# A change to a kernel

A Trainium2 kernel in raw Bass. Each change is traced through the code before it is run; then its result is given, and at the end why.

## The inputs

From the reference program:

~~~python
D_MODEL = 1024
BATCH = 1
SEQ = 256
DEPTH = 2
DEC_BATCH = 1
DEC_SEQ = 2048
PAST_LEN = 128
GRID_W = 64
HEAD_DIM = 64
NORM_EPS = 1e-6
MLSTM_HEADS = 4
MLSTM_W = MLSTM_HEADS * HEAD_DIM
MLSTM_CHUNK = 128
CONV_K = 3
FGATE_BIAS = 3.0
GQA_Q_HEADS = 6
GQA_KV_HEADS = 2
GQA_W = GQA_Q_HEADS * HEAD_DIM
GQA_KV_W = GQA_KV_HEADS * HEAD_DIM
AXIS_DIM = HEAD_DIM // 2
ROPE_THETA = 10000.0
Q_BLOCK = 128
DIL_PATTERNS = ((128, 1), (512, 4), (2048, 16))
DIL_HEADS_PER_GROUP = 2
DIL_HEADS = DIL_HEADS_PER_GROUP * len(DIL_PATTERNS)
DIL_W = DIL_HEADS * HEAD_DIM
MIX_W = MLSTM_W + GQA_W + DIL_W
IN_SPLITS = (MLSTM_W, MLSTM_W, MLSTM_W, MLSTM_W, 4 * MLSTM_HEADS, MLSTM_W,
             GQA_W, GQA_KV_W, GQA_KV_W, GQA_W,
             DIL_W, DIL_W, DIL_W, DIL_W)
IN_COLS = sum(IN_SPLITS)
kernel_name = 'hybrid_mlstm_gqa_dilated_encoder'
F32 = jnp.float32
_drawn_inputs = setup_inputs
def setup_inputs(seed: int = 0) -> dict:
    key = jax.random.key(seed)
    ks = jax.random.split(key, 12)
    nrm = lambda k, s: jax.random.normal(k, s, dtype=F32)
    gate_mask = jnp.asarray(np.repeat(np.array([0.0, 1.0, 0.0, 1.0], np.float32), MLSTM_HEADS))
    return {
        'x_prompt': nrm(ks[0], (BATCH, SEQ, D_MODEL)),
        'x_sample': nrm(ks[1], (DEC_BATCH, DEC_SEQ, D_MODEL)),
        'norm_pre': 1.0 + 0.02 * nrm(ks[2], (DEPTH, D_MODEL)),
        'w_in': nrm(ks[3], (DEPTH, D_MODEL, IN_COLS)) * D_MODEL ** -0.5,
        'mlstm_gate_bias': FGATE_BIAS * gate_mask + 0.1 * nrm(ks[4], (DEPTH, 4 * MLSTM_HEADS)),
        'mlstm_conv_w': nrm(ks[5], (DEPTH, CONV_K, 2 * MLSTM_W)) * CONV_K ** -0.5,
        'mlstm_conv_b': 0.02 * nrm(ks[6], (DEPTH, 2 * MLSTM_W)),
        'mlstm_out_gain': 1.0 + 0.02 * nrm(ks[7], (DEPTH, MLSTM_W)),
        'gqa_q_norm': 1.0 + 0.02 * nrm(ks[8], (DEPTH, HEAD_DIM)),
        'gqa_k_norm': 1.0 + 0.02 * nrm(ks[9], (DEPTH, HEAD_DIM)),
        'w_out': nrm(ks[10], (DEPTH, MIX_W, D_MODEL)) * MIX_W ** -0.5,
        'norm_post': 1.0 + 0.02 * nrm(ks[11], (DEPTH, D_MODEL)),
    }
def setup_inputs(seed=0):
    import zlib
    import numpy as np
    out = dict(_drawn_inputs(seed))
    spreads = {}
    factors = {'gqa_q_norm': 8.0, 'gqa_k_norm': 8.0}
    for name, (base, spread) in spreads.items():
        noise = np.random.default_rng([zlib.crc32(name.encode()), seed]).standard_normal(out[name].shape)
        drawn = base * np.exp(spread * noise) if base else spread * noise
        out[name] = jnp.asarray(drawn.astype(out[name].dtype))
    for name, factor in factors.items():
        out[name] = (out[name] * factor).astype(out[name].dtype)
    return out
~~~

## The kernel

This version passes the check below. Parts that the changes do not touch are left out, as marked.

~~~python
from contextlib import ExitStack
import numpy as np
import concourse.bass as bass
from concourse import mybir
F32 = mybir.dt.float32
F32R = mybir.dt.float32r
ALU = mybir.AluOpType
ACT = mybir.ActivationFunctionType
AX = mybir.AxisListType
P = 128
D_MODEL = 1024
KT = D_MODEL // P
# ... lines 13 to 17 left out
HD = 64
EPS = 1e-6
DMA = 16
CT_MQ, CT_MK, CT_MV = 0, 2, 4
CT_Z, CT_MO = 6, 14
CT_GQ, CT_GK, CT_GV = 16, 19, 20
CT_GATES = 21
CT_DILATED = 22
NCT = 31
CHUNK = 384
NCH = TOK // CHUNK
GQ_HEADS, KV_HEADS = 6, 2
GQ_PER_KV = GQ_HEADS // KV_HEADS
QC = 512
NQC = DEC_SEQ // QC
DIL = ((128, 1), (512, 4), (2048, 16))
NG = len(DIL)
SIDE = 64
PADTOK = SIDE + TOK + SIDE
MH = 4
GR = MH * NT
# ... lines 39 to 41 left out
        self.engine, self.sem, self.base, self.n = engine, sem, base, 0
# ... lines 43 to 52 left out
    before = sum(STORES[s][u] for s in steps[:steps.index(step)])
# ... lines 54 to 75 left out
def at(i, n=1):
    return bass.ds(i, n)
def bc_free(ap, n):
    return ap.unsqueeze(2).to_broadcast([*ap.shape, n])
def rows_of(dram, row0, nrows, col0, ncols):
    return dram[at(row0, nrows), at(col0, ncols)]
KW = P + 2 * SIDE
# ... lines 83 to 88 left out
def zeroed_at(i):
    return NPRE + 2 + i // NZERO * 18 + i % NZERO if i < NG * NZERO else NPRE + 72 + i % NZERO
def zero_regions(k, zeros):
    def halves(planes):
        for e in range(2):
            rows = slice((1 - e) * HD, (2 - e) * HD)
            yield (planes[e, rows, :].rearrange("d (n t) -> d n t", t=SIDE),
                   zeros[rows, :].unsqueeze(1).to_broadcast([HD, TOK // SIDE, SIDE]))
# ... lines 97 to 103 stand in the diff
ORDER = ([CT_DILATED + NG * kind + g for g in range(NG) for kind in range(3)] + list(range(CT_Z, CT_Z + 5))
         + ROTATED + [CT_GATES] + SMOOTHED + [CT_MV, CT_MV + 1, CT_GV] + list(range(CT_Z + 5, CT_Z + 10)))
NDIL = 3 * NG
DL_FIRST = 26
GATES_AT = ORDER.index(CT_GATES) * NCH + NCH + 3
ML_AT = 158
LEAD_AT = ML_AT + NT + 1
MAX_AT = LEAD_AT + 4
# ... lines 112 to 123 left out
def is_stored(s):
    return s >= NDIL * NCH and ORDER[s // NCH] not in ROTATED + SMOOTHED + TURNED
# ... lines 126 to 133 left out
def turned_raw(s):
    n = chunk_of(TURNED, s)
    return n if n is not None and ORDER[s // NCH] not in SMOOTHED else None
def turned_late(s):
    n = chunk_of(TURNED, s)
    return n if n is not None and ORDER[s // NCH] in SMOOTHED else None
def project(k, L, gate_cols, decay, zeros, ident, cols):
    nc = k.nc
    NBLK = NG * NT
    NL, NX, NTR, NML = 3, 4, 3, 3
    W = HD + 1
    NSTEP = 2 * NT
    PER = NT // NCH
    NSLOT = NCT * NCH
    NROT, NSM, NTURN = len(ROTATED) * NCH, len(SMOOTHED) * NCH, TM * NCH
    with ExitStack() as ctx:
        h_lo = sbuf(k, ctx, "h_lo", [P, KT, TOK], F32R)
        with ExitStack() as room:
            qk, mb = ([sbuf(k, room, f"ml_{x}{u}", z) for u in range(NML)] for x, z in (("qk", [P, 6, P]), ("mb", [P, MH, P])))
            kw, causal = (sbuf(k, room, "ml_" + x, z) for x, z in (("kw", [P, MH, HD]), ("causal", [P, 2, P])))
            ml_kv = [sbuf(k, room, f"ml_kv{u}", [P, 2 * MH, W]) for u in range(NML)]
            state, nd, ml_den = (pair(k, room, "ml_" + x, z) for x, z in (
                ("state", [P, 2, 2 * W]), ("nd", [P, MH, W]), ("den", [P, MH])))
# ... lines 157 to 176 left out
        with ExitStack() as rows_room:
            rows = [sbuf(k, rows_room, f"pn_x{u}", [P, D_MODEL]) for u in range(NX)]
# ... lines 179 to 200 left out
        ps_s = [psum(k, ctx, f"dl_ps_s{u}", [P, 2, KW]) for u in range(2)]
# ... lines 202 to 204 left out
        ps_i, ps_n, ps_c = [ps_o, ps_t[0][:].rearrange("p i c -> p (i c)")], ps_v[:].rearrange("p i c -> p (i c)"), ps_t[1][:].rearrange("p i c -> p (i c)")
# ... lines 206 to 221 left out
        loaded = [k.sem(f"dl_loaded{i}") for i in range(NL)]
# ... lines 223 to 233 left out
        y_stored = [k.sem(f"sm_stored{i}") for i in range(4)]
# ... lines 235 to 238 left out
        NA, NV = 14, 32
# ... lines 240 to 247 left out
        def blocks(s):
            j = s - DL_FIRST
            return [i if 0 <= i < NBLK else None for i in (j + 2, j + 1, j)]
# ... lines 251 to 254 left out
        def dilation(pos):
            ct = ORDER[pos] - CT_DILATED
            return divmod(ct, NG) if ct >= 0 else None
# ... lines 258 to 270 left out
        def raw(s):
            return ring[:, tokens(s)]
        def tokens(s):
            return slice(s % NCH * CHUNK, (s % NCH + 1) * CHUNK)
        def row_tokens(t):
            return slice(t * P, (t + 1) * P)
        def of_two(total, u):
            return len(range(u, total, 2))
        def past_transfers(engine, sems, total, each, n):
            if n > 0:
# ... lines 281 to 287 stand in the diff
        def past_first_room(engine):
            engine.wait_ge(stored[0], stored_before(NDIL + 1))
            past(engine, out_ok, NBLK, NBLK)
            for u in range(2):
                engine.wait_ge(dl_stored[u], (L + 1) * (NBLK // 2) * DMA)
        def past_second_room(engine):
            past(engine, lo_ok, NROT, NROT)
            for u in range(2):
                past_transfers(engine, rot_stored, NROT, 1, NROT - u)
        def past_third_room(engine):
            past(engine, tt_turned, NTURN, 2 * NCH)
            for i in range(4):
                engine.wait_ge(y_stored[i], y_stored_value(NSM - 4 + i))
# ... lines 301 to 306 left out
        def past_mlstm(engine):
            past(engine, mm_ok, NSTEP, NSTEP)
# ... lines 309 to 312 left out
        def past_ml_loaded(engine, m):
            past(engine, ml_loaded[m % NML], NSTEP // NML * 3 * DMA, (m // NML + 1) * 3 * DMA)
        def ml_beside(s):
            n = s - ML_AT
            return [m for m in (2 * n, 2 * n + 1) if -2 <= m < NSTEP]
        def gate(which, d, c):
            t = gate_cols[:, d * 4 + which, :].rearrange("p (h c) -> p h c", c=NT)
            return t[:, :, at(c)].rearrange("p h x -> p (h x)")
        def heads(ps):
            return ps[:, 0:MH * W].rearrange("p (h e) -> p h e", e=W)
# ... lines 323 to 327 left out
        def _(sp):
# ... lines 329 to 331 left out
            def load_rows(t):
                past(sp, h_turned, NT, t - NX + 1)
                sp.dma_start(rows[t % NX][:], k.a["y" if L else "x_all"][row_tokens(t), :]).then_inc(x_in[t % NX], DMA)
# ... lines 335 to 341 left out
            def store_columns(pos):
# ... lines 343 to 351 left out
                else:
                    for h in range(2):
                        rows = slice(h * HD, (h + 1) * HD)
                        sp.dma_start(k.a["dil_q"][g, h, rows], stage[u][rows, :]).then_inc(stored[u], DMA)
            def store_chunk(s):
# ... lines 357 to 361 left out
                sp.dma_start(k.a["proj"][ORDER[s // NCH]][:, tokens(s)], raw(s)).then_inc(stored[s % 2], DMA)
            def load_block(j):
# ... lines 364 to 373 left out
                sp.dma_start(q[i][:], k.a["dil_q"][g][:, :, n * P:(n + 1) * P].rearrange("h p t -> p h t")).then_inc(loaded[i], DMA)
                sp.dma_start(kv[i][:], k.a["dil_kv"][g][:, :, n * P:n * P + KW].rearrange("c p t -> p c t")).then_inc(loaded[i], DMA)
                sp.dma_start(dist[i][:], k.a["dil_dist"][g, n]).then_inc(loaded[i], DMA)
            def store_block(j):
                past(sp, out_ok, NBLK, j + 1)
                sp.dma_start(k.a["dil_out"][j // NT, (j % NT) * P:(j % NT + 1) * P, :],
                             out[j % 2][:].rearrange("p h e -> p (h e)")).then_inc(dl_stored[j % 2], DMA)
            def load_gates():
# ... lines 382 to 387 left out
                for d in range(2):
                    for t, r in ((gi, 0), (gf, MH)):
                        rows = k.a["proj"][CT_GATES, d * 2 * MH + r:d * 2 * MH + r + MH, :]
                        sp.dma_start(t[d][:], rows.rearrange("h (c l) -> (h c) l", l=P)).then_inc(g_in, DMA)
# ... lines 392 to 395 left out
            def load_ends():
                sp.wait_ge(hop, (L * 8 + 2) * DMA)
                for d in range(2):
                    sp.dma_start(m_in[d][:], k.a["gate_ends"][d].rearrange("(h c) x -> h c x", h=MH)).then_inc(hop, DMA)
            def store_stabilisers():
                sp.wait_ge(sv, L * NV + NV2)
                for d in range(2):
                    sp.dma_start(k.a["gate_m"][d].rearrange("(h c) -> h c", h=MH), m_out[d][:]).then_inc(hop, DMA)
# ... lines 404 to 412 left out
            def load_decays():
                sp.wait_ge(g_out, (L * 8 + 4) * DMA)
                for d in range(2):
                    for half in range(2):
                        dec_e = k.a["gate_dec"][d].rearrange("(r e c) -> e r c", e=2, c=NT)[half]
                        sp.dma_start(decay[half * HD:(half + 1) * HD, d], dec_e.partition_broadcast(HD)).then_inc(g_out, DMA)
            def load_trig(r, s):
# ... lines 420 to 423 left out
                sp.dma_start(trig[r % 2][:], k.a["trig"][:, :, tokens(s)].rearrange("x p t -> p x t")).then_inc(trig_in[r % 2], DMA)
            def swap_halves(r, s):
                past_evicted(sp, s)
                past(sp, add_ok, NROT, r - 1)
                for i in range(2):
                    sp.dma_start(swapped[r % 2][i:P:2, :], ring[1 - i:P:2, tokens(s)]).then_inc(sw_in[r % 2], DMA)
            def store_rotated(r, s):
                j = ORDER[s // NCH] - CT_GQ
                past(sp, lo_ok, NROT, r + 1)
                sp.dma_start(k.a["gqk"][:, j][:, :, tokens(s)].rearrange("x p t -> p x t"), parts[r % 2][:].bitcast(F32)
                             ).then_inc(rot_stored[r % 2], DMA)
# ... lines 435 to 446 stand in the diff
                past(sp, tt_ok, NTURN, n + 1)
                sp.dma_start(k.a["tokmaj"][tokens(s), col * P:(col + 1) * P].rearrange("(n p) c -> p n c", p=P),
                             t_out[n % 2][:]).then_inc(t_stored[n % 2], DMA)
            def load_step(m):
                (d, c), u = step(m), m % NML
                if m == 0:
                    past_fourth_room(sp)
# ... lines 454 to 456 left out
                past(sp, mm_ok, NSTEP, m - NML + 1)
                sp.dma_start(qk[u][:], k.a["mqk"][:, :, row_tokens(c)].rearrange("c p t -> p c t")).then_inc(ml_loaded[u], DMA)
                sp.dma_start(ml_kv[u][:, :, 0:HD],
                             k.a["tokmaj"][row_tokens(c), 0:2 * MH * HD].rearrange("t (h e) -> t h e", e=HD)).then_inc(ml_loaded[u], DMA)
                M_rows = k.a["gate_M"][d].rearrange("(h c) l -> c h l", c=NT)[at(c)].rearrange("c h l -> (c h) l")
                sp.dma_start(mb[u][:], M_rows.partition_broadcast(P)).then_inc(ml_loaded[u], DMA)
            def store_step(m):
                d, c = step(m)
                past(sp, h_out_ok, NSTEP, m + 1)
# ... lines 466 to 497 left out
            for s in range(NPRE, NSLOT + 1):
# ... lines 499 to 518 left out
                for m in ml_beside(s):
                    if 0 <= m - 1:
                        store_step(m - 1)
                    if 0 <= m < NSTEP - NML:
                        load_step(m + NML)
                if s == ML_AT + NT:
                    store_step(NSTEP - 1)
# ... lines 526 to 529 left out
                if chunk_of(ROTATED, s - 2) is not None:
                    load_trig(chunk_of(ROTATED, s - 2), s - 2)
                    swap_halves(chunk_of(ROTATED, s - 2), s - 2)
                if chunk_of(ROTATED, s - 6) is not None:
                    store_rotated(chunk_of(ROTATED, s - 6), s - 6)
                if chunk_of(SMOOTHED, s - 5) is not None:
                    store_smooth(chunk_of(SMOOTHED, s - 5), s - 5)
                late = turned_late(s - 6) if chunk_of(SMOOTHED, s - 6) is not None else None
                if late is not None:
                    store_turned(late, s - 6)
                if turned_raw(s - 3) is not None:
                    store_turned(turned_raw(s - 3), s - 3)
            for u in range(2):
                sp.wait_ge(stored[u], stored_value(L, "project", u, STORES["project"][u]))
                sp.wait_ge(dl_stored[u], (L + 1) * (NBLK // 2) * DMA)
                past_transfers(sp, rot_stored, NROT, 1, NROT - u)
                past_transfers(sp, t_stored, NTURN, 1, NTURN - u)
            for u in range(4):
                sp.wait_ge(y_stored[u], y_stored_value(NSM - 4 + u))
# ... lines 549 to 557 left out
        def _(pe):
            def chunk(s, rows_=range(KT)):
                pos, c = place(s)
                u, tok = pos % 2, slice(c * CHUNK, (c + 1) * CHUNK)
# ... lines 562 to 567 left out
                for t in rows_:
                    for i, (wt, ht) in enumerate(((w_hi, h_hi), (w_hi, h_lo), (w_lo, h_hi))):
                        mm = pe.matmul(acc[s % 2][:, 0:CHUNK], wt[u][:, t, :], ht[:, t, tok],
                                       start=(t == 0 and i == 0), stop=(t == KT - 1 and i == 2))
                if KT - 1 in rows_:
                    mm.then_inc(done, 1)
            def turn_rows(t):
                past(pe, h_ok, NT, t + 1)
                past(pe, hlo_ok, NT, t - NTR + 1)
                for j in range(KT):
                    mm = pe.transpose(tr[t % NTR][:, j, :], rows[t % NX][:, j * P:(j + 1) * P], ident)
# ... lines 579 to 590 stand in the diff
                mm.then_inc(vt_ok, 1)
            def turn(j):
                u = j % 2
                past(pe, p_ok, NBLK, j + 1)
                past(pe, pt_ok, NBLK, j - 1)
                for h in range(2):
                    for t in range(2):
                        mm = pe.transpose(ps_t[u][:, h * 2 + t, :], sb_[u][:, h, t * P:(t + 1) * P], ident)
                mm.then_inc(turned, 1)
            def weigh(j):
                u = j % 2
                past(pe, pt_ok, NBLK, j + 1)
                past(pe, vc_ok, NBLK, j + 1)
                past(pe, out_ok, NBLK, j)
                for h in range(2):
                    for t in range(2):
                        mm = pe.matmul(ps_o[:, h * HD:(h + 1) * HD], pt[:, h * 2 + t, :],
                                       v_t[:, place_of_values(j, t), h * HD:(h + 1) * HD], start=(t == 0), stop=(t == 1))
                mm.then_inc(pv_ok, 1)
            def turn_gates():
                past(pe, sv, NV, NV)
                for d in range(2):
                    for i, t in enumerate((a_, wi, em, kws)):
                        mm = pe.transpose(ps_g[d][:, i, 0:GR], t[d][:], ident[0:GR, 0:GR])
                    mm.then_inc(g_turned, 1)
            def sum_squares(r):
                if r == 0:
                    past(pe, fill_ok, NFILL, NFILL)
                    past(pe, bias_ok, NBLK, NBLK)
                past(pe, sq_ok, NROT, r + 1)
                past(pe, lnss_ok, NROT, r - 1)
                bank = ps_s[r % 2][:].rearrange("p h t -> p (h t)")[:, 0:CHUNK]
                pe.matmul(bank, blk[:], sq[r % 2][:], start=True, stop=True).then_inc(ss_ok, 1)
            def turn_chunk(n, source):
                if n == 0:
                    past(pe, pt_ok, NBLK, NBLK)
                past(pe, tt_ok, NTURN, n - 1)
                for i in range(CHUNK // P):
                    mm = pe.transpose(ps_t[n % 2][:, i, :], source[:, i * P:(i + 1) * P], ident)
                mm.then_inc(tt_turned, 1)
            def ml_scores(m):
                u = m % NML
                if m == 0:
# ... lines 634 to 642 stand in the diff
                if m == 0:
# ... lines 644 to 651 stand in the diff
                for pr in range(2):
                    both_ = slice(pr * 2, pr * 2 + 2)
                    mm = pe.matmul(ps_c[:, pr * 2 * W:(pr + 1) * 2 * W], kw[:, both_, :].rearrange("p e f -> p (e f)"),
                                   ml_kv[u][:, MH + pr * 2:MH + pr * 2 + 2, :].rearrange("p e f -> p (e f)"),
                                   start=True, stop=True)
                mm.then_inc(inc_ok, 1)
                past(pe, at_ok, NSTEP, m + 1)
                past(pe, nd_ok, NSTEP, m)
                for h in range(MH):
                    mm = pe.matmul(ps_n[:, h * W:(h + 1) * W], mb[u][:, h, :], ml_kv[u][:, MH + h, :], start=True, stop=True)
                mm.then_inc(mm_ok, 1)
            def max_product(m):
                if m == 0:
                    pe.wait_ge(kv_in, (L + 1) * 2 * DMA)
                    pe.wait_ge(q_in, (L * GQ_HEADS + 1) * 3 * DMA)
                    past(pe, at_ok, NSTEP, NSTEP)
                past(pe, max_read, NMAX, m - 1)
                pe.matmul(ps_s[m % 2][:].rearrange("p h t -> p (h t)"), q_hi2[:, m // 4 * P:(m // 4 + 1) * P],
                          k_both[:, SEQ + m % 4 * QC:SEQ + (m % 4 + 1) * QC], start=True, stop=True).then_inc(max_done, 1)
            def max_rows():
                past(pe, nmax_ga, NITEM, 1)
                for q_ in range(4):
                    mm = pe.matmul(ps_s[0][:].rearrange("p h t -> p (h t)")[0:2, q_ * P:(q_ + 1) * P], k_nmax[0][:, q_, :],
                                   ident_r[:], start=True, stop=True)
                mm.then_inc(row_done, 1)
# ... lines 677 to 679 left out
                more = list(range(PER * c + PER, min(PER * c + 2 * PER, NT)))
                for t in more[:1]:
                    turn_rows(t)
                chunk(2 * c)
                for t in more[1:]:
                    turn_rows(t)
                chunk(2 * c + 1)
            for s in range(NPRE, NSLOT):
# ... lines 688 to 705 stand in the diff
                    max_product(m)
                if s == MAX_AT + NMAX0 // MAXES:
                    max_rows()
                if chunk_of(ROTATED, s - 3) is not None:
                    sum_squares(chunk_of(ROTATED, s - 3))
                if turned_raw(s - 2) is not None:
                    past_evicted(pe, s - 2)
                    turn_chunk(turned_raw(s - 2), raw(s - 2))
                if turned_late(s - 5) is not None:
                    v = chunk_of(SMOOTHED, s - 5)
                    past(pe, smooth_ok, NSM, v + 1)
                    turn_chunk(turned_late(s - 5), y[v % 4])
        def past_chunk(engine, s):
            if is_stored(s):
                past_stored(engine, s)
            r, v, n = chunk_of(ROTATED, s), chunk_of(SMOOTHED, s), turned_raw(s)
            if r is not None:
# ... lines 723 to 725 left out
            if v is not None:
                past(engine, conv_ok, NSM, v + (2 if s % NCH + 1 < NCH else 1))
            if n is not None:
# ... lines 729 to 752 left out
        def _(act):
# ... lines 754 to 760 left out
            def root_mean_square(t):
                u, st = t % NX, Steps(act, stats, (L * NT + t) * 2)
                act.wait_ge(x_in[u], (L * len(range(u, NT, NX)) + t // NX + 1) * DMA)
                st.mark(nc.scalar.activation(h_lo[:, :, row_tokens(t)], rows[u][:].rearrange("p (j c) -> p j c", c=P), ACT.Square,
# ... lines 765 to 780 left out
            def copy_values(j):
                past(act, vt_ok, NBLK, j + 1)
                past(act, pv_ok, NBLK, j - 1)
# ... lines 784 to 786 left out
            def copy_turned(j):
                u = j % 2
                past(act, p_ok, NBLK, j + 1)
                past(act, lse_ok, NBLK, j - 1)
                nc.scalar.activation(lnd[u][:], den[u][:, 0:2], ACT.Ln).then_inc(ln_ok, 1)
                past(act, turned, NBLK, j + 1)
                past(act, pv_ok, NBLK, j)
# ... lines 794 to 827 left out
            def root(r):
                past(act, ss_ok, NROT, r + 1)
                past(act, lo_ok, NROT, r - 1)
                bank = ps_s[r % 2][:].rearrange("p h t -> p (h t)")[:, 0:CHUNK]
# ... lines 832 to 835 left out
                past(act, sum_ok, NROT, r + 1)
                past_transfers(act, rot_stored, NROT, 1, r - 1)
                nc.scalar.copy(parts[r % 2][:, 0, :], rs[r % 2][:]).then_inc(hi_ok, 1)
            def middle_tap(v, s):
                ct = ORDER[s // NCH]
                if v == 0:
                    act.wait_ge(const_in, consts_value(L, "project"))
                    past_second_room(act)
# ... lines 844 to 850 stand in the diff
                t = e[v % 2]
                past(act, conv_ok, NSM, v + 1)
                past(act, smooth_ok, NSM, v - 1)
                nc.scalar.activation(t[:], y[v % 4][:], ACT.Abs).then_inc(log_ok, 1)
                past(act, log_ok, NSM * 3, v * 3 + 1)
                nc.scalar.activation(t[:], t[:], ACT.Exp, scale=-1.0).then_inc(log_ok, 1)
                past(act, log_ok, NSM * 3, v * 3 + 2)
                nc.scalar.activation(t[:], t[:], ACT.Ln, bias=cols["one"]).then_inc(log_ok, 1)
# ... lines 859 to 861 left out
            def ml_weights(m):
                (d, c), u = step(m), m % NML
                past(act, arg_ok, NSTEP, m + 1)
                for h in range(MH):
                    ins = nc.scalar.activation(mb[u][:, h, :], mb[u][:, h, :], ACT.Exp, bias=gate_cols[:, d * 4, at(c + h * NT)])
# ... lines 867 to 873 left out
            def row():
                past(act, row_done, NITEM, 1)
                past(act, ga_fill_v, NFILLV_GA, 4)
                nc.scalar.copy(q_lom[HD:HD + 1, :], ps_s[0][:].rearrange("p h t -> p (h t)")[0:1, :]).then_inc(row_ok, 1)
# ... lines 878 to 882 left out
            act.dma_start(pre_gain[:], k.a["gain_pre"][at(L), :].partition_broadcast(P)).then_inc(gain_in, DMA)
# ... lines 884 to 903 left out
            for s in range(NPRE, NSLOT):
# ... lines 905 to 909 left out
                scored, turning, _ = blocks(s)
                if turning is not None:
# ... lines 912 to 943 left out
        def _(dve):
# ... lines 945 to 951 left out
            def scale_rows(t):
                u = t % NX
                past(dve, rstd_ok, NT, t + 1)
                nc.vector.scalar_tensor_tensor(out=rows[u][:], in0=rows[u][:], scalar=stat[u][:, 2:3], in1=pre_gain[:],
                                               op0=ALU.mult, op1=ALU.mult).then_inc(h_ok, 1)
# ... lines 957 to 972 left out
            def denominators(j):
                u = j % 2
                past(dve, ln_ok, NBLK, j + 1)
                past(dve, out_ok, NBLK, j - 1)
                nc.vector.reciprocal(den[u][:, 2:4], den[u][:, 0:2]).then_inc(chain, 1)
                past(dve, dl_stored[u], NBLK // 2 * DMA, j // 2 * DMA)
                lse = out[u][:, :, HD:HD + 1].rearrange("p h x -> p (h x)")
                nc.vector.tensor_tensor(lse, lnd[u][:], nmax[u][:], ALU.subtract).then_inc(lse_ok, 1)
            def output(j):
                u = j % 2
                past(dve, pv_ok, NBLK, j + 1)
                past(dve, lse_ok, NBLK, j + 1)
                past(dve, chain, NBLK, j + 1)
                nc.vector.tensor_tensor(out[u][:, :, 0:HD], ps_o[:, 0:2 * HD].rearrange("p (h e) -> p h e", e=HD),
                                        bc_free(den[u][:, 2:4], HD), ALU.mult).then_inc(out_ok, 1)
            def gate_sums():
# ... lines 989 to 1001 left out
                for d in range(2):
                    st.mark(nc.vector.tensor_tensor_scan(flow(b, d), flow(mn, d), zero[:], 0.0, ALU.add, ALU.add))
                st.join()
                for d in range(2):
                    st.mark(nc.vector.scalar_tensor_tensor(out=a_[d][:], in0=gi[d][:], scalar=bias[:, 2 * d:2 * d + 1],
                                                           in1=b[d][:], op0=ALU.add, op1=ALU.subtract))
# ... lines 1008 to 1014 left out
            def gate_stabilisers():
                st = gates
                dve.wait_ge(hop, (L * 8 + 4) * DMA)
                def run(d, out_, in_):
                    st.mark(nc.vector.tensor_tensor_scan(m_out[d][:, out_], m_in[d][:, in_, 0], m_in[d][:, in_, 1], 0.0,
                                                         ALU.max, ALU.add))
                run(0, slice(1, NTP), slice(0, NTP - 1))
                run(0, slice(NTP + 1, NT), slice(NTP, NT - 1))
                run(1, slice(0, NTP - 1), slice(1, NTP))
                run(1, slice(NT - 2, NTP - 1, -1), slice(NT - 1, NTP, -1))
# ... lines 1025 to 1027 left out
            def gate_maxima():
                st = gates
                dve.wait_ge(hop, (L + 1) * 8 * DMA)
                for d in range(2):
                    st.mark(nc.vector.tensor_tensor_scan(flow(M, d), flow(a_, d), zero[:], m_col[d][:, 0:1], ALU.max, ALU.add))
                st.join()
                for d in range(2):
                    st.mark(nc.vector.tensor_tensor(bm[d][:], b[d][:], M[d][:], ALU.add))
                    st.mark(nc.vector.tensor_scalar(n_end[d][:, 0:1], ends_of(M, d), -1.0, None, ALU.mult))
                for d in range(2):
                    st.mark(nc.vector.tensor_scalar(n_end[d][:, 1:2], ends_of(M, d), -1.0, None, ALU.mult))
            def gate_carries():
                st = gates
                dve.wait_ge(sa, L * NA + NA)
                for d in range(2):
                    st.mark(nc.vector.tensor_scalar(wi[d][:], wi[d][:], carries[:, d:d + 1], None, ALU.mult))
                    st.mark(nc.vector.tensor_scalar(dec[d][:], dec[d][:], carries[:, d:d + 1], None, ALU.mult))
                assert st.n == NV3, st.n
            def ml_start():
                past_fourth_room(dve)
                for d in range(2):
                    nc.vector.memset(state[d][:], 0.0).then_inc(ml_fill, 1)
                for u in range(NML):
                    nc.vector.memset(ml_kv[u][:, MH:, HD:W], 1.0).then_inc(ml_fill, 1)
                past(dve, ml_fill, 2 + NML, 2 + NML)
            def weigh_scores(m):
                u = m % NML
                past(dve, ml_w_ok, NSTEP, m + 1)
                past(dve, ml_s_ok, NSTEP, m + 1)
                nc.vector.tensor_tensor(mb[u][:], mb[u][:], ps_s[m % 2][:].rearrange("p h (x t) -> p (h x) t", t=P),
                                        ALU.mult).then_inc(at_ok, 1)
            def ml_outputs(m):
                d, c = step(m)
                st = Steps(dve, ml_chain, (L * NSTEP + m) * 4)
# ... lines 1062 to 1072 stand in the diff
                past(dve, nd_ok, NSTEP, m + 1)
                dcol = nd[d][:, :, HD:W].rearrange("p h x -> p (h x)")
                st.mark(nc.vector.scalar_tensor_tensor(out=ml_den[d][:], in0=dcol, scalar=-1.0, in1=dcol,
                                                       op0=ALU.mult, op1=ALU.max))
                st.join()
                st.mark(nc.vector.tensor_tensor(ml_den[d][:], ml_den[d][:], gate(2, d, c), ALU.max))
                st.join()
                st.mark(nc.vector.reciprocal(ml_den[d][:], ml_den[d][:]))
                st.join()
                nc.vector.tensor_tensor(nd[d][:, :, 0:HD], nd[d][:, :, 0:HD], bc_free(ml_den[d][:], HD), ALU.mult).then_inc(h_out_ok, 1)
# ... lines 1083 to 1089 left out
            def maximum(m):
                past(dve, max_done, NMAX, m + 1)
                nc.vector.tensor_reduce(mx[0][:, m // 4, m % 4:m % 4 + 1], ps_s[m % 2][:].rearrange("p h t -> p (h t)"), AX.X,
# ... lines 1093 to 1096 left out
            def scale_gains():
                dve.wait_ge(const_in, consts_value(L, "project"))
                for t in (gain, gain_sw):
                    nc.vector.tensor_tensor(t[:], t[:], scale[:], ALU.mult).then_inc(fill_ok, 1)
                past(dve, fill_ok, NFILL, NFILL)
            def rotate(r, s):
# ... lines 1103 to 1108 left out
                nc.vector.scalar_tensor_tensor(out=t1[u][:], in0=raw(s), scalar=gain[:, j:j + 1], in1=trig[u][:, 0, :],
                                               op0=ALU.mult, op1=ALU.mult).then_inc(t1_ok, 1)
                past(dve, t1_ok, NROT, r + 1)
                past(dve, x_ok, NROT, r + 1)
                nc.vector.scalar_tensor_tensor(out=t1[u][:], in0=swapped[u][:], scalar=gain_sw[:, j:j + 1], in1=t1[u][:],
                                               op0=ALU.mult, op1=ALU.add).then_inc(add_ok, 1)
            def normalise(r):
# ... lines 1116 to 1118 left out
                nc.vector.tensor_tensor(rs[u][:], t1[u][:], rs[u][:], ALU.mult).then_inc(sum_ok, 1)
# ... lines 1120 to 1123 left out
            def outer_taps(v, s):
                ct, t = ORDER[s // NCH], y[v % 4]
# ... lines 1126 to 1133 left out
                for i, (f, g, s0, s1) in enumerate(spans):
                    f = max(f, s0 + 1)
                    ins = nc.vector.scalar_tensor_tensor(out=t[:, f - a:g - a], in0=x[:, f - 1:g - 1], scalar=par[:, ct, 0:1],
                                                         in1=t[:, f - a:g - a], op0=ALU.mult, op1=ALU.add)
                st.mark(ins)
                st.join()
                for i, (f, g, s0, s1) in enumerate(spans):
                    g = min(g, s1 - 1)
                    ins = nc.vector.scalar_tensor_tensor(out=t[:, f - a:g - a], in0=x[:, f + 1:g + 1], scalar=par[:, ct, 2:3],
                                                         in1=t[:, f - a:g - a], op0=ALU.mult, op1=ALU.add)
# ... lines 1144 to 1148 left out
            def gated(v, s):
                ct = ORDER[s // NCH]
                past(dve, sig_ok, NSM, v + 1)
                nc.vector.scalar_tensor_tensor(out=y[v % 4][:], in0=y[v % 4][:], scalar=sm_scale[:, ct:ct + 1], in1=e[v % 2][:],
                                               op0=ALU.mult, op1=ALU.mult).then_inc(smooth_ok, 1)
# ... lines 1154 to 1172 left out
            evict(dve, copy, NPRE - 1, ev_dve)
            for s in range(NPRE, NSLOT):
                for new in range(3, NCT):
                    if s == split_slot(new):
                        split(new)
                if s == NPRE + 1:
                    scale_gains()
                for half in range(2):
# ... lines 1181 to 1197 stand in the diff
                    ml_start()
                if s == LEAD_AT:
                    fill_queries()
                for m in maxes_beside(s):
                    maximum(m)
                if chunk_of(ROTATED, s - 5) is not None:
                    low_part(chunk_of(ROTATED, s - 5))
                if chunk_of(ROTATED, s - 4) is not None:
                    normalise(chunk_of(ROTATED, s - 4))
                if chunk_of(ROTATED, s - 3) is not None:
                    rotate(chunk_of(ROTATED, s - 3), s - 3)
                if chunk_of(SMOOTHED, s - 4) is not None:
                    gated(chunk_of(SMOOTHED, s - 4), s - 4)
                if chunk_of(SMOOTHED, s - 2) is not None:
                    outer_taps(chunk_of(SMOOTHED, s - 2), s - 2)
                if chunk_of(SMOOTHED, s - 3) is not None:
                    log_sigmoid(chunk_of(SMOOTHED, s - 3))
        @block.gpsimd
        def _(pool):
            def sine_part(r):
# ... lines 1218 to 1220 left out
                nc.gpsimd.tensor_tensor(swapped[u][:], swapped[u][:], trig[u][:, 1, :], ALU.mult).then_inc(x_ok, 1)
            def mask(m):
                d, u = m % 2, m % NML
                past_ml_loaded(pool, m)
                nc.gpsimd.tensor_tensor(mb[u][:], causal[:, d, :].unsqueeze(1).to_broadcast([P, MH, P]), mb[u][:],
                                        ALU.subtract).then_inc(arg_ok, 1)
            def weigh_keys(m):
                (d, c), u = step(m), m % NML
                past_ml_loaded(pool, m)
                past(pool, inc_ok, NSTEP, m)
                nc.gpsimd.tensor_tensor(kw[:], ml_kv[u][:, 0:MH, 0:HD], bc_free(gate(3, d, c), HD), ALU.mult).then_inc(kw_ok, 1)
# ... lines 1232 to 1236 left out
            for m in range(1, NSTEP + 1):
                if m < NSTEP:
# ... lines 1239 to 1242 left out
NZ = 8
def finish_buffers(k, ctx):
    b = {}
    b["z"] = [sbuf(k, ctx, f"fi_z{v}", [P, NZ + 2, P]) for v in range(3)]
    b["hm"] = [sbuf(k, ctx, "fi_hm0", [P, 2, MH, HD])]
    b["eo"] = sbuf(k, ctx, "fi_eo", [P, MH, HD])
# ... lines 1249 to 1252 left out
    b["hm"] += [sbuf(k, ctx, f"fi_hm{v}", [P, 2, MH, HD]) for v in (1, 2)]
    b["dl"] = [sbuf(k, ctx, f"fi_dl{v}", [P, NG, 2, HD + 1]) for v in range(3)]
    b["gq"] = [sbuf(k, ctx, "fi_gq0", [P, 3, P])]
    b["hsq"] = sbuf(k, ctx, "fi_hsq", [P, MH, HD])
    b["hst"] = sbuf(k, ctx, "fi_hst", [P, 3, MH])
# ... lines 1258 to 1275 left out
def finish(k, L, ident, cols, w_hi, w_lo, buffers, banks, past_gqo):
    nc = k.nc
    NV = 4
# ... lines 1279 to 1283 left out
    loaded = [k.sem(f"fi_loaded{v}") for v in range(NV)]
# ... lines 1285 to 1308 left out
    def sync(sp):
        def loads(c):
# ... lines 1311 to 1315 left out
            for g, (_, dil) in enumerate(DIL):
                seq = k.a["dil_out"][g][s0:s1, :].rearrange("(r j) e -> j r e", r=dil)
                sp.dma_start(dl[v][:, g].rearrange("p h e -> p (h e)"), seq[at((c * P - s0) // dil, P // dil)]).then_inc(s, DMA)
# ... lines 1319 to 1323 left out
        def load_gains(part):
            if part == 0:
                sp.dma_start(mgain[:], k.a["gain_mlstm"][at(L)].rearrange("a p c -> p (a c)")).then_inc(const_in, DMA)
            else:
                sp.dma_start(gpost[:], k.a["gain_post"][at(L), :].partition_broadcast(P)).then_inc(const_in, DMA)
# ... lines 1329 to 1340 left out
    def gpsimd(pool):
        def add_directions(c):
            v = c % NV
            pool.wait_ge(loaded[v], loaded_value(c))
            nc.gpsimd.tensor_tensor(hm[v][:, 0], hm[v][:, 0], hm[v][:, 1], ALU.add).then_inc(hs_ok, 1)
# ... lines 1346 to 1351 left out
        def mix_gq(c):
# ... lines 1353 to 1356 left out
            nc.gpsimd.tensor_tensor(mix[:, 2:5, :], gq[v][:], z[v][:, 2:5, :], ALU.mult).then_inc(gqz_ok, 1)
        def residual(c):
# ... lines 1359 to 1362 left out
            nc.gpsimd.tensor_tensor(xo[u][:], x[u][:], y[:], ALU.add).then_inc(x_ok, 1)
# ... lines 1364 to 1372 left out
    def scalar(act):
        def log_part(c, steps=(0, 1, 2)):
            t, v = e[c % 2], c % NV
            st = Steps(act, sig_chain, number(c) * 2 + steps[0])
            if 0 in steps:
                act.wait_ge(loaded[v], loaded_value(c))
# ... lines 1379 to 1422 left out
    def vector(dve):
        def squares(c):
# ... lines 1425 to 1436 left out
            nc.vector.tensor_reduce(hst[:, 0, :], hsq[:], AX.X, ALU.add).then_inc(hss_ok, 1)
            return st
        def normalise(c, st):
# ... lines 1440 to 1451 left out
            nc.vector.tensor_tensor(hm[v][:, 0], eo[:], bc_free(hst[:, 2, :], HD), ALU.mult).then_inc(hn_ok, 1)
        def gate_mixed(c, st):
# ... lines 1454 to 1462 left out
            nc.vector.tensor_tensor(mix[:, 5:8, :], ps_d[:, 0:3, :], z[v][:, 5:8, :], ALU.mult).then_inc(mix_ok, 1)
# ... lines 1464 to 1467 left out
        def scale_rows(c):
# ... lines 1469 to 1471 left out
            nc.vector.scalar_tensor_tensor(out=y[:], in0=ps_y[c % 2][:], scalar=yst[:, 2:3], in1=gpost[:],
                                           op0=ALU.mult, op1=ALU.mult).then_inc(yn_ok, 1)
# ... lines 1474 to 1491 left out
    def tensor(pe):
        def turn_o(c):
            past(pe, sig_ok, c + 1)
            for j in range(2):
                mm = pe.transpose(ps_o[:, j * P:(j + 1) * P], e[c % 2][:, NZ + j, :], ident)
            mm.then_inc(o_ok, 1)
        def turn_heads(c):
# ... lines 1499 to 1502 left out
            for g in range(NG):
                mm = pe.transpose(ps_d[:, g, :], od[:, g].rearrange("p h e -> p (h e)"), ident)
            mm.then_inc(turned, 1)
        def multiply(c, half):
# ... lines 1507 to 1512 left out
            for t in range(KT):
                mm = pe.matmul(ps_y[u][:, cols_], m_lo[u][:, t, :], w_hi[:, t, cols_], start=False, stop=(t == KT - 1))
# ... lines 1515 to 1526 left out
def attend_gqa(k, L, lead, ident, cols, zeros, w_hi, w_lo):
# ... lines 1528 to 1530 left out
    with ExitStack() as ctx:
# ... lines 1532 to 1556 left out
        ps_s = [psum(k, ctx, f"ga_ps_s{r}", [P, QC]) for r in range(2)]
# ... lines 1558 to 1565 left out
        (scored, phi_ok, exped, plo_pool, plo_dve, pv_done, max_done, max_read, nmax_ok, row_done, row_ok, rden_ok, o_ok) = (
            k.sem("ga_" + s) for s in ("scored", "phi_ok", "exped", "plo_pool", "plo_dve", "pv_done", "max_done",
# ... lines 1568 to 1624 left out
        def _(sp):
# ... lines 1626 to 1633 left out
            def load_w(i):
                t, half = w_half(i)
                past(sp, wlo_ok, WEIGHTS, NCT + i - 1)
                sp.dma_start(w_raw[(NCT + i) % 2][:], k.a["w_out"][L, t][:, half]).then_inc(w_in[(NCT + i) % 2], DMA)
# ... lines 1638 to 1685 left out
        def _(pe):
# ... lines 1687 to 1697 left out
            def max_rows(o):
                past(pe, nmax_ok, NI, o + 1)
                for q in range(width(o) // P):
                    mm = pe.matmul(ps_m[0:2, q * P:(q + 1) * P], nmax[o % 2][:, q, :], ident_r[:], start=True, stop=True)
                mm.then_inc(row_done, 1)
            def scores(f):
# ... lines 1704 to 1710 left out
                pe.matmul(ps_s[f % 2][:, 0:w], k_one[g][:, tile], q_lom[c][:, 0:w], start=False, stop=True).then_inc(scored, 1)
            def weigh(f):
                o, kt = TILES[f]
                g, u, w, r = ITEMS[o][0] // GQ_PER_KV, bank(o), width(o), f % 4
                first, last = f == FIRST[o], f + 1 == FIRST[o + 1]
                if first:
                    past(pe, o_ok, NI, before_in_bank(o))
                past(pe, phi_ok, NTILE, f + 1)
                pe.matmul(ps_o[u][:, 0:w], v_hi[g][:, key_tile(f), :], p_hi[r][:, 0:w], start=first, stop=False)
                pe.matmul(ps_o[u][:, 0:w], v_lo[g][:, key_tile(f), :], p_hi[r][:, 0:w], start=False, stop=False)
                low_ready(pe, f)
                pe.matmul(ps_o[u][:, 0:w], v_hi[g][:, key_tile(f), :], p_lo[r][:, 0:w], start=False, stop=last).then_inc(pv_done, 1)
# ... lines 1723 to 1755 left out
        def _(act):
            def exp_tile(f):
# ... lines 1758 to 1760 left out
                nc.scalar.activation(p_hi[r][:, 0:w], ps_s[f % 2][:, 0:w], ACT.Exp).then_inc(phi_ok, 1)
                low_ready(act, f - 2)
                nc.scalar.activation(prob[f % 2][:, 0:w], ps_s[f % 2][:, 0:w], ACT.Exp).then_inc(exped, 1)
# ... lines 1764 to 1785 left out
            for f in range(NTILE):
# ... lines 1787 to 1803 left out
                if f in SPLIT_AT:
                    i = SPLIT_AT.index(f)
                    t, half = w_half(i)
                    act.wait_ge(w_in[(NCT + i) % 2], weights_value(L, NCT + i))
                    nc.scalar.copy(w_hi[:, t, half], w_raw[(NCT + i) % 2][:]).then_inc(whi_ok, 1)
# ... lines 1809 to 1828 left out
        def _(pool):
            add_directions, gate, mix_gq, slot = gpsimd(pool)
            for f in range(NTILE):
                if not by_dve(f):
                    low_half(pool, nc.gpsimd, f, plo_pool)
                elif f - 4 in SPLIT_AT:
                    i = SPLIT_AT.index(f - 4)
                    t, half = w_half(i)
# ... lines 1837 to 1850 left out
        def _(dve):
# ... lines 1852 to 1871 left out
            def output(o):
                u, w = bank(o), width(o)
                divided.join()
                before = len([j for j in range(o) if bank(j) == u])
                if before:
                    dve.wait_ge(stored[u], stored_from(u, before))
                nc.vector.tensor_tensor(o_t[u][:, 0:w], ps_o[u][0:HD, 0:w], rden[u][:, 0:w], ALU.mult).then_inc(o_ok, 1)
# ... lines 1879 to 1916 left out
def constants():
    c = {"ident": np.eye(P, dtype=np.float32)}
    half = HD // 2
# ... lines 1920 to 1950 left out
def encoder(nc, arrays):
    with ExitStack() as ctx:
# ... lines 1953 to 1970 left out
        decay = sbuf(k, ctx, "decay", [P, 2, 2, NT])
# ... lines 1972 to 1992 left out
        for L in range(DEPTH):
# ... lines 1994 to 1999 left out
def laid_out(inputs):
# ... lines 2001 to 2007 left out
    halves = np.arange(HD).reshape(2, HD // 2).T.reshape(-1)
# ... lines 2009 to 2014 left out
    qk = np.stack([np.tile(f["gqa_q_norm"][:, halves], (1, 2))] * 3 + [np.tile(f["gqa_k_norm"][:, halves], (1, 2))], axis=-1)
# ... lines 2016 to 2036 left out
~~~

## The check

Each version is built for the chip and then run in the instruction-level simulator with its race detector on. The run must end, and the outputs must be finite and agree with the reference within bounds. A version can fail by a data race, a semaphore race, a deadlock, NaN or inf, wrong values, a read of memory that it has not written, or a refusal by the build. The simulator fills memory that was never written with NaN and refuses most reads of bytes that still belong to an earlier tile.

## Change 1, to the kernel above

~~~diff
--- before.py
+++ after.py
@@ -97,7 +97,7 @@
     groups = [[(k.a["dil_kv"][g, c, :, a:a + SIDE], zeros[:]) for a in (0, SIDE + TOK) for c in range(2)]
               + list(halves(k.a["dil_q"][g])) for g in range(NG)]
     return [region for group in groups for region in group] + [
-        region for r in range(2) for region in halves(k.a["mqk"][2 + 2 * r:4 + 2 * r])]
+        region for r in range(2) for region in halves(k.a["mqk"][2 * r:2 * r + 2])]
 ROTATED = [CT_GK, CT_GQ, CT_GQ + 1, CT_GQ + 2]
 SMOOTHED = [CT_MK, CT_MK + 1, CT_MQ, CT_MQ + 1]
 TURNED = [CT_MK, CT_MK + 1, CT_MV, CT_MV + 1, CT_GV]
@@ -281,7 +281,7 @@
                 u = (n - 1) % len(sems)
                 engine.wait_ge(sems[u], (L * len(range(u, total, len(sems))) + (n - 1) // len(sems) + 1) * each * DMA)
         def y_transfers(v):
-            return 2 if SMOOTHED[v // NCH] in TURNED else 1
+            return 1 if SMOOTHED[v // NCH] in TURNED else 2
         def y_stored_value(v):
             u = v % 4
             return (L * sum(y_transfers(i) for i in range(u, NSM, 4)) + sum(y_transfers(i) for i in range(u, v + 1, 4))) * DMA
@@ -435,12 +435,12 @@
             def store_smooth(v, s):
                 ct = ORDER[s // NCH]
                 past(sp, smooth_ok, NSM, v + 1)
-                if ct < CT_MK:
-                    sp.dma_start(k.a["mqk"][ct - CT_MQ][:, tokens(s)], y[v % 4][:]).then_inc(y_stored[v % 4], DMA)
+                if ct >= CT_MK:
+                    sp.dma_start(k.a["mqk"][4 + ct - CT_MK][:, tokens(s)], y[v % 4][:]).then_inc(y_stored[v % 4], DMA)
                 else:
                     for half in range(2):
                         rows = slice(half * HD, (half + 1) * HD)
-                        sp.dma_start(k.a["mqk"][2 + (ct - CT_MK) * 2 + half, rows, tokens(s)], y[v % 4][rows, :]
+                        sp.dma_start(k.a["mqk"][(ct - CT_MQ) * 2 + half, rows, tokens(s)], y[v % 4][rows, :]
                                      ).then_inc(y_stored[v % 4], DMA)
             def store_turned(n, s):
                 col = {CT_MK: 0, CT_MK + 1: 1, CT_MV: 2, CT_MV + 1: 3, CT_GV: 4}[ORDER[s // NCH]]
@@ -579,12 +579,12 @@
                 mm.then_inc(h_turned, 1)
             def score(j):
                 u, i = j % 2, j % NL
-                pe.wait_ge(loaded[i], (L * (NBLK // NL) + j // NL + 1) * 3 * DMA)
                 past(pe, bias_ok, NBLK, j - 1)
                 for h in range(2):
                     mm = pe.matmul(ps_s[u][:, h, :], q[i][:, h, :], kv[i][:, 0, :], start=True, stop=True)
                 mm.then_inc(s_ok, 1)
             def turn_values(j):
+                pe.wait_ge(loaded[j % NL], (L * (NBLK // NL) + j // NL + 1) * 3 * DMA)
                 past(pe, vc_ok, NBLK, j)
                 for t in new_values(j):
                     mm = pe.transpose(ps_v[:, t, :], kv[j % NL][:, 1, t * P:(t + 1) * P], ident)
@@ -634,9 +634,9 @@
                     past(pe, lnss_ok, NROT, NROT)
                 past_ml_loaded(pe, m)
                 past(pe, at_ok, NSTEP, m - 1)
-                for h in range(MH):
-                    mm = pe.matmul(ps_s[m % 2][:].rearrange("p h t -> p (h t)")[:, h * P:(h + 1) * P], qk[u][:, 2 + h, :],
-                                   qk[u][:, h // 2, :], start=True, stop=True)
+                for pr in range(2):
+                    mm = pe.matmul(ps_s[m % 2][:].rearrange("p h t -> p (h t)")[:, pr * KW:(pr + 1) * KW], qk[u][:, 4 + pr, :],
+                                   qk[u][:, pr * 2:pr * 2 + 2, :], start=True, stop=True)
                 mm.then_inc(ml_s_ok, 1)
             def ml_products(m):
                 (d, c), u = step(m), m % NML
@@ -644,8 +644,8 @@
                     past(pe, ml_fill, 2 + NML, 2 + NML)
                     past(pe, tt_ok, NTURN, NTURN)
                 past(pe, state_ok, NSTEP, m - 1)
-                for pr in range(2):
-                    pe.matmul(ps_i[m % 2][:, pr * 2 * W:(pr + 1) * 2 * W], qk[u][:, pr, :], state[d][:, pr, :],
+                for h in range(MH):
+                    pe.matmul(ps_i[m % 2][:, h * W:(h + 1) * W], qk[u][:, h, :], state[d][:, h // 2, h % 2 * W:(h % 2 + 1) * W],
                               start=True, stop=True)
                 past(pe, kw_ok, NSTEP, m + 1)
                 past(pe, state_ok, NSTEP, m)
@@ -688,18 +688,18 @@
                 for half in range(2):
                     chunk(s, range(half * KT // 2, (half + 1) * KT // 2))
                     for m in ml_beside(s)[half:half + 1]:
+                        if 0 <= m + 1 < NSTEP:
+                            ml_scores(m + 1)
                         if m >= 0:
                             ml_products(m)
-                        if 0 <= m + 1 < NSTEP:
-                            ml_scores(m + 1)
                 scored, turning, weighed = blocks(s)
-                if scored is not None:
-                    score(scored)
-                    turn_values(scored)
+                if weighed is not None:
+                    weigh(weighed)
                 if turning is not None:
                     turn(turning)
-                if weighed is not None:
-                    weigh(weighed)
+                if scored is not None:
+                    turn_values(scored)
+                    score(scored)
                 if s == GATES_AT + 14:
                     turn_gates()
                 for m in maxes_beside(s):
@@ -844,7 +844,7 @@
                 past_evicted(act, s)
                 if v >= 4:
                     act.wait_ge(y_stored[v % 4], y_stored_value(v - 4))
-                    if SMOOTHED[(v - 4) // NCH] in TURNED:
+                    if y_transfers(v - 4) == 1:
                         past(act, tt_turned, NTURN, v - 4 + 1)
                 nc.scalar.activation(y[v % 4][:], raw(s), ACT.Identity, scale=par[:, ct, 1:2], bias=par[:, ct, 3:4]).then_inc(mid_ok, 1)
             def log_part(v):
@@ -1062,11 +1062,10 @@
                 past(dve, mm_ok, NSTEP, m + 1)
                 past(dve, mh_stored[d], NT * DMA, m // 2 * DMA)
                 st.mark(nc.vector.tensor_tensor(nd[d][:], heads(ps_i[m % 2]), bc_free(gate(1, d, c), W), ALU.mult))
-                for h in range(MH):
-                    pr, rows, own = h // 2, slice(h % 2 * HD, (h % 2 + 1) * HD), slice(h % 2 * W, (h % 2 + 1) * W)
+                for pr in range(2):
                     ins = nc.vector.scalar_tensor_tensor(
-                        out=state[d][rows, pr, own], in0=state[d][rows, pr, own], scalar=decay[rows, d, pr, at(c)],
-                        in1=ps_c[rows, h * W:(h + 1) * W], op0=ALU.mult, op1=ALU.add)
+                        out=state[d][:, pr, :], in0=state[d][:, pr, :], scalar=decay[:, d, pr, at(c)],
+                        in1=ps_c[:, pr * 2 * W:(pr + 1) * 2 * W], op0=ALU.mult, op1=ALU.add)
                 ins.then_inc(state_ok, 1)
                 st.join()
                 nc.vector.tensor_tensor(nd[d][:], nd[d][:], heads(ps_n), ALU.add).then_inc(nd_ok, 1)
@@ -1181,17 +1180,17 @@
                     if half and s % 2 == 1:
                         evict(dve, copy, s, ev_dve)
                     for m in ml_beside(s)[half:half + 1]:
+                        if 0 <= m + 1 < NSTEP:
+                            weigh_scores(m + 1)
                         if m >= 0:
                             ml_outputs(m)
-                        if 0 <= m + 1 < NSTEP:
-                            weigh_scores(m + 1)
                 scored, turning, weighed = blocks(s)
+                if weighed is not None:
+                    output(weighed)
+                if turning is not None:
+                    denominators(turning)
                 if scored is not None:
                     bias_scores(scored)
-                if turning is not None:
-                    denominators(turning)
-                if weighed is not None:
-                    output(weighed)
                 if s - GATES_AT in GATE_STEPS:
                     GATE_STEPS[s - GATES_AT]()
                 if s == ML_AT - 3:
~~~

### Trace

Step 1. The hunks in order.
- `zero_regions`: the zeroed mqk planes become 2r and 2r+1 (0..3) instead of 2..5.
- `y_transfers`: the 1 and 2 swap, which moves `y_stored` thresholds.
- `store_smooth`: K goes whole to planes 4 and 5, Q goes by halves to planes 0..3.
- `score`/`turn_values`: the `loaded` wait moves into `turn_values`.
- `ml_scores`: two 256-column matmuls in bank `ps_s[m % 2]`.
- `ml_products`: four 65-column matmuls into `ps_i[m % 2]`.
- PE slot loop: scores(m+1) before products(m); weigh, turn, turn_values, score.
- `middle_tap`: the condition is written with `y_transfers`.
- `ml_outputs`: two full-height state updates.
- DVE slot loop: weigh_scores(m+1) before ml_outputs(m); output, denominators, bias_scores.

Step 2. Does every byte of mqk get the right writer? `halves` takes plane e and zeroes rows (1-e)*64 to (2-e)*64. For r=0, plane 0 has rows 64..127 zeroed and plane 1 has rows 0..63. The store for ct=0, half 0 writes plane 0 rows 0..63; half 1 writes plane 1 rows 64..127. For ct=1 the index is 2+half, planes 2 and 3. K with ct=2,3 goes to planes 4 and 5. All 6 planes of `qk` [P, 6, P] are covered, and zero writes and data writes are disjoint. The region count and the order of the list stay the same. The waits that guard the zeroes are in left-out lines, and their counts have not moved.

Step 3. Do the `y_stored` counts match the DMAs? TOK is 2304, NCH is 6, NSM is 24. v=0..11 are K (one DMA each) and v=12..23 are Q (two each). For u=0: v=0,4,8 give 16,32,48; v=12 gives 80, v=16 gives 112, v=20 gives 144. The layer total is 9 transfers, and L=1 starts from 9*16=144. `middle_tap` at v=4 waits for 16, at v=16 for 80, at v=20 for 112. Transfer v on that semaphore is issued only after its `smooth_ok`, which follows this wait, so no later increments can fill an earlier count. The Trainium skill's DMA page demands the full 16 per DMA, and each threshold is a full sum.

Step 4. Is the PE's read of y still guarded before `middle_tap` overwrites it? `if y_transfers(v - 4) == 1` is true exactly for K, whose column tiles are in TURNED, so the `tt_turned` wait of v-3 remains for the same v as before.

Step 5. Dilated PE order: can `score` read before its load? In each slot `turn_values(scored)` runs before `score(scored)` on the PE and holds `wait_ge(loaded[j % NL], ... * 3 * DMA)`. For j=0 that is 48, for j=3 it is 96. `score(j)` follows on the same queue, after that wait.

Step 6. What may overwrite q and kv too early? `vt_ok` no longer implies that score is finished. The waits of `load_block` are left out. It also overwrites `dist[i]`, for which an order after `bias_scores` is needed, and that in turn needs `s_ok`. No printed line shows a hole; this stays a small unknown.

Step 7. Does the new dilated order form a cycle? Take the slot with blocks (j+2, j+1, j).
- PE weigh(j) waits `pt_ok` and `vc_ok` j+1, from ACT work on block j, and `out_ok` j, from DVE output(j-1); all belong to earlier slots.
- PE turn(j+1) waits `p_ok` j+2 and `pt_ok` j.
- turn_values(j+2) waits `vc_ok` j+2, from copy_values(j+1).
- score(j+2) waits `bias_ok` j+1.
- DVE output(j) waits `pv_ok` j+1, from the PE's first item, and `lse_ok` j+1 of the last slot.
- denominators(j+1) waits `ln_ok` j+2, which needs only `p_ok` j+2 and `lse_ok` j.
- bias_scores(j+2) then needs score(j+2).

A cycle would need ACT to do block j+2's exponentials before `copy_turned(j+1)`, or copy_values(j+2) before the exponentials of j+1. ACT's first printed branch is `if turning is not None:`; its body is left out. At the ends, slots 24, 25, 78 and 79 have some None items, which only removes waits.

Step 8. Dilated hazards. `ps_o` is rewritten by weigh(j+1) after `out_ok` j+1, `ps_t[u]` after `pt_ok`, and `ps_s[u]` by score(j+2) after `bias_ok` j+1, which is block j's read. Each wait still stands beside its write.

Step 9. The mLSTM order. n=-1 gives m=-2 and -1: only scores(0) and weigh_scores(0). m=0: the PE runs scores(1) with `at_ok` 0, then products(0) with `kw_ok` 1 and `at_ok` 1. DVE weigh_scores(1) needs `ml_s_ok` 2, already ahead of products(0) on the PE; then ml_outputs(0) needs `mm_ok` 1. A middle trip, m=17: scores(18) waits `at_ok` 17, so weigh_scores(16), the last reader of `ps_s[0]`, is done. Last, m=35: products(35) and outputs(35) only. weigh_scores(m+1) also needs `ml_w_ok` m+2: mask(m+1) waits its load, which waits `mm_ok` m-1, from products(m-2). `weigh_keys(m)` waits `inc_ok` m. Neither reaches products(m), so no ring closes in the printed lines.

Step 10. Score shapes. lhsT is `qk[u][:, 4 + pr, :]`, 128 by 128; the moving operand `qk[u][:, pr * 2:pr * 2 + 2, :]` is [128, 2, 128], so 256 columns. Output columns are pr*256 to pr*256+256 with KW=256, 2048 bytes in all, one bank. The 3-D input against a 2-D output has equal element counts; whether the builder wants equal ranks is not printed, and the planes are adjacent anyway. Head 2pr+e meets zeros in the other half of q, so only its own 64 rows sum. `weigh_scores` reads [p, 4, 128] in head order, which agrees.

Step 11. Products. Head h uses `qk[u][:, h, :]` and `state[d][:, h // 2, h % 2 * W:...]`, [128, 65], to columns h*65, up to 260 as before. Each `start=True` clears bits but not data, as the Trainium skill's PSUM page says, and no group accumulates further, so the four neighbours keep their values. Overwriting `ps_i` needs `state_ok` m-1, whose increment comes after outputs(m-2) has read that bank.

Step 12. State update: do the cross blocks harm? `ps_c` columns pr*130..pr*130+129 were already written on all 128 partitions by the increment matmul, cross terms included. `state` is memset whole to 0.0. `decay[:, d, pr, at(c)]` is a [128,1] scalar; `load_decays` fills both halves. Cross blocks are finite products of k and v, decayed like the rest, and the q planes multiply them by the written zeros, giving 0. The own blocks are as before. Only one input lies in PSUM, and the SBUF operands start at partition 0. The `state` write follows `mm_ok` m+1, after the PE's reads; `state_ok` on the second instruction covers the first on the FIFO queue.

Step 13. Forecast. No fault was found in the printed lines. The riskiest access is the full-height state read in `ml_products`, which is right only because of the zero halves of q; `region for r in range(2) for region in halves(k.a["mqk"][2 * r:2 * r + 2])` together with the matching Q store closes it. What remains is ACT's unseen order (deadlock), `load_block`'s unseen waits (race), and the 3-D moving operand. The version is expected to pass.

Verdict before the run: it passes the check (chance of passing: 87 in 100).

### Result

The version passed the check.

## Why change 1 passed

A near version failed with a data race:

~~~text
RaceCondition: Single-core race (core 0)
READ(dl_kv00) without proper synchronization with prior op WRITE(dl_kv00) that updates dl_loaded0 to 32, but this READ only waited on dl_loaded0 >= 0. The prior op is SDMA packets on HWDGE queue of SP (qSPDynamicHW) engines 0,1,2,3,4,5,6,7,8,9,10,11,12,13,14,15 (#43 on engine 0).
Prior Instruction I-153 :  SP DMACopy out=[dt.float32@dl_kv00_set:[[512, 128], [256, 2], [1, 256]]] in=[dt.float32@dil_kv_set:[[2432, 128], [311296, 2], [1, 256]]] queue=qSPDynamicHW mode=Copy oob_is_err=True cce_op=AluOpType.bypass single_packet=False ant_dge_precooked=True  update:S[dl_loaded0]+=16
[cut]
~~~

From that version to this one:

~~~diff
--- before.py
+++ after.py
@@ -580,5 +580,4 @@
             def score(j):
                 u, i = j % 2, j % NL
-                pe.wait_ge(loaded[i], (L * (NBLK // NL) + j // NL + 1) * 3 * DMA)
                 past(pe, bias_ok, NBLK, j - 1)
                 for h in range(2):
@@ -586,4 +585,5 @@
                 mm.then_inc(s_ok, 1)
             def turn_values(j):
+                pe.wait_ge(loaded[j % NL], (L * (NBLK // NL) + j // NL + 1) * 3 * DMA)
                 past(pe, vc_ok, NBLK, j)
                 for t in new_values(j):
~~~

The easiest break is the first PE read of a freshly loaded dilated block. The slot loop now runs `turn_values(scored)` before `score(scored)`, and `turn_values` reads `kv[j % NL][:, 1, ...]`, which SP's DMAs fill. The line that keeps this right is `pe.wait_ge(loaded[j % NL], (L * (NBLK // NL) + j // NL + 1) * 3 * DMA)`, now the first statement of `turn_values`. For j=0 in layer 0 it asks for 48, all three loads of the block. `score(j)` follows on the same PE queue, so its reads of q and kv are covered too.

The near version kept that wait in `score`, behind the transposes. Its message says so: a READ of `dl_kv00` "only waited on dl_loaded0 >= 0", while the kv DMA I-153 brings the semaphore to 32. The message does not print the reader; likely it is the transpose in `turn_values(0)`. The code sets the rule: a wait that covers the load must stand before the first reader in queue order. The DMA skill page adds that only the full count means the data has landed.

The mLSTM half holds because `ct` and `half` store Q rows only where `halves` leaves them unzeroed, so the cross blocks of `state` meet zeros.

The trace in hindsight. The forecast was right. Step 5 decided it: it found the `loaded` wait at the head of `turn_values`, with 48 for j=0 and 96 for j=3, both correct on recount.

Step 4 holds: the code waits for `tt_turned` count v-4+1 = v-3, as the step says. The `y_stored` sums of step 3 (16, 32, 48, 80, 112, 144) recount correctly, as do 260 columns and 2048 bytes. 

Steps 2, 6 and 7 rested on left-out lines: the zero-store guard, `load_block`'s waits and ACT's order. The pass settles them for the simulator, with the legality of the 3-D moving operand in step 10. Chip behaviour is not run.

To carry over. When calls on one engine queue are reordered, find which call now first reads the DMA-filled buffer and check that the full-count wait stands before that read, not in the call that used to come first.
